# A change to a kernel

A Trainium2 kernel in raw Bass. Each change is traced through the code before it is run; then its result is given, and at the end why.

## The inputs

From the reference program:

~~~python
D_MODEL = 1024
BATCH = 1
SEQ = 256
DEPTH = 2
GRID_W = 64
CTX_LEN = 256
N_MIXERS = 2
MIXER_ATTN = 0
MIXER_POOL = 1
N_HEADS = 8
HEAD_DIM = 64
V_DIM = 2 * HEAD_DIM
QK_WIDTH = N_HEADS * 2 * HEAD_DIM
V_WIDTH = N_HEADS * V_DIM
ROPE_BASE = 10000.0
ROPE_PAIRS_PER_AXIS = HEAD_DIM // 4
POOL_WINDOWS = (2, 4, 8, 16)
N_POOL_GROUPS = len(POOL_WINDOWS)
POOL_GROUP = D_MODEL // N_POOL_GROUPS
D_FF = -(-8 * D_MODEL // (3 * 256)) * 256
Q_BLOCK = 128
ALPHA = (2.0 * DEPTH) ** 0.25
BETA = (8.0 * DEPTH) ** -0.25
LN_EPS = 1e-5
N_MOD = 6
N_ATTN_LAYERS = (DEPTH + 1) // 2
N_POOL_LAYERS = DEPTH // 2
DEPTH_2 = 1
NORM_EPS = 1e-6
REL_BUCKETS = 32
REL_MAX_DIST = 2048
A_HEADS = 8
A_IDX_HEADS = 4
A_IDX_DIM = 64
A_TOPK_MAX = 256
B_HEADS = 8
B_KV_HEADS = 2
B_GROUP = B_HEADS // B_KV_HEADS
B_CMP_LEN = 32
B_CMP_STRIDE = 16
B_SEL_LEN = 64
B_SEL_TOPK_MAX = 16
B_WINDOW = 512
B_Q_BLOCK = 64
C_GROUPS = ((128, 1), (512, 4), (2048, 16))
C_HEADS_PER_GROUP = 4
C_PAD = 2048
def setup_inputs(seed=0):
    out = dict(first_inputs(seed))
    for name, value in second_inputs(seed + 1).items():
        if name != "x":
            out[name + "_2"] = value
    return out
def setup_inputs(seed=0):
    import zlib
    import numpy as np
    out = dict(_drawn_inputs(seed))
    spreads = {}
    factors = {'b_mod': 4.26,
     'attn_lambda': 8.0,
     'attn_subln_g': 22.889,
     'pool_scale': 20.444,
     'qk_norm_g_2': 3.462}
    for name, (base, spread) in spreads.items():
        noise = np.random.default_rng([zlib.crc32(name.encode()), seed]).standard_normal(out[name].shape)
        drawn = base * np.exp(spread * noise) if base else spread * noise
        out[name] = jnp.asarray(drawn.astype(out[name].dtype))
    for name, factor in factors.items():
        out[name] = (out[name] * factor).astype(out[name].dtype)
    return out
~~~

## The kernel

This version passes the check below. Parts that the changes do not touch are left out, as marked.

~~~python
from contextlib import ExitStack
import numpy as np
import concourse.bass as bass
from concourse import mybir
F32 = mybir.dt.float32
F32R = mybir.dt.float32r
ALU = mybir.AluOpType
ACT = mybir.ActivationFunctionType
AX = mybir.AxisListType.X
P = 128
SEQ = 256
TT = SEQ // P
D = 1024
KC = D // P
NB = 512
# ... lines 16 to 69 left out
def shape_constants():
    t = np.arange(SEQ)
    inv = np.power(np.float32(10000.0), -np.arange(16, dtype=np.float32) / np.float32(16))
    row = np.repeat(np.arange(SEQ // GRID_W, dtype=np.float32), GRID_W)
    col = np.tile(np.arange(GRID_W, dtype=np.float32), SEQ // GRID_W)
    ang = np.concatenate([row[:, None] * inv, col[:, None] * inv], axis=-1).astype(np.float32)
# ... lines 76 to 82 stand in the diff
    cmp_mask = np.where(cend[None, :] <= t[:, None], 0.0, NEG).reshape(TT, P, N_CMP)
    cmp_mask = cmp_mask.transpose(1, 0, 2).reshape(P, -1)
    table = np.concatenate([np.eye(P), rope_cos, causal, cmp_mask], axis=1).astype(np.float32)
    d = SEQ - 1 - np.arange(SROW)
    n = np.maximum(d, 0)
    exact = BUCKETS // 2
    nf = np.maximum(n, 1).astype(np.float32)
    large = exact + (np.log(nf / np.float32(exact)) / np.float32(np.log(MAX_DIST / exact))
                     * np.float32(BUCKETS - exact)).astype(np.int32)
    bucket = np.where(n < exact, n, np.minimum(large, BUCKETS - 1))
    onehot = ((bucket[None, :] == np.arange(BUCKETS)[:, None]) & (d >= 0)).astype(np.float32)
    rowmask = np.zeros((REL_HEADS, SROW), np.float32)
# ... lines 95 to 97 left out
    pool = np.zeros((len(POOL_WINDOWS), SEQ, SEQ), np.float32)
    for g, w in enumerate(POOL_WINDOWS):
        lo, hi = np.clip(t - w // 2, 0, SEQ), np.clip(t + w - w // 2, 0, SEQ)
        inside = (t[:, None] >= lo[None, :]) & (t[:, None] < hi[None, :])
        pool[g] = inside / (hi - lo)[None, :].astype(np.float32) - np.eye(SEQ)
# ... lines 103 to 109 stand in the diff
    out = []
    def add(key, w, kg, chunks, lo, hi, at=None):
        at = kg * PK if at is None else at
        src = w[at * P:(at + chunks) * P, lo:hi].rearrange("(c p) n -> p c n", p=P)
# ... lines 114 to 143 left out
    for kind, nb, br, kg in DENSE:
        key = dense_key(kind, nb, br) + (kg,)
# ... lines 146 to 157 left out
def build(nc, a, out, scratch):
    panels = w_panels(a)
    panel_at = {key: i for i, (key, *_) in enumerate(panels)}
    with ExitStack() as ctx:
        def sb(name, cols, parts=P):
            return ctx.enter_context(nc.sbuf_tensor(name, [parts, cols], F32))
        def sem(name):
            return ctx.enter_context(nc.semaphore(name))
        def v3(ap, a_):
            return ap.rearrange("p (a b) -> p a b", a=a_)
# ... lines 168 to 180 left out
        big = sb("big", 16384)
# ... lines 182 to 186 left out
        y_tok = sb("y_tok", TT * D)[:].rearrange("p (t n) -> p t n", t=TT)
# ... lines 188 to 210 left out
        srow, mod_rows = srow_raw[0:REL_HEADS, :], srow_raw[:, 0:D // 4]
        posT = sb("posT", 32)
        lam = sb("lam", 8)
# ... lines 214 to 220 stand in the diff
        ffT = [v3(p_[:], FC) for p_ in ff_parts]
        whole = v3(big[:, 6144:10240], KC)
        lat_whole = v3(big[:, 6144:6144 + KC * SEQ], KC)
        shift_sums = v3(big[:, 11264:13312], KC)
        pool_m = v3(big[:, 13312:15360], TT * 4)
        pscale = big[:, 15360:16384]
        pooledT = v3(big[:, 2048:4096], KC)
# ... lines 228 to 231 left out
        prob = [aux[:, 9216 + NB * i:9216 + NB * i + NB] for i in range(6)] + \
               [big[:, 10240 + NB * i:10240 + NB * i + NB] for i in range(2)]
        aT = v3(y_tok[:, 1, :], 2)
        o_rows = [y_tok[:, 0, 0:NB], y_tok[:, 0, NB:2 * NB], big[:, 11264:11264 + NB], aT[:, 0, :]]
        z = v3(big[:, 0:TT * ZW], TT)
        ft = v3(big[:, TT * ZW:TT * ZW + 28 * SEQ], 28)
# ... lines 238 to 240 left out
        y_flat = y_tok.rearrange("p t n -> p (t n)")
# ... lines 242 to 263 left out
        colsrc, possrc, oh_sb, rm_sb, rel_sb = (
            big[0:N_COLS, 0:P], big[0:32, 128:256], big[0:32, 256:640], big[0:REL_HEADS, 640:1024],
            big[0:32, 1024:1024 + REL_HEADS])
        lam_in = v3(big[:, 1100:1356], 4)
        lnsrc = big[0:8 * KC, 1356:1356 + P]
        banks_raw = ctx.enter_context(nc.psum_tensor("bank", [P, 8 * NB], F32))
        psum = [banks_raw[:, NB * i:NB * i + NB] for i in range(8)]
        filled = [sem(f"bank_filled{i}") for i in range(8)]
        emptied = [sem(f"bank_emptied{i}") for i in range(8)]
        w_landed = [sem(f"w_landed{i}") for i in range(RING)]
        w_used = sem("w_used")
        w_hi, w_lo, w_lo_mix, h_hi = sem("w_hi_by_act"), sem("w_lo_by_dve"), sem("mix_lo_by_pool"), sem("h_hi_done")
        odd_whole = sem("odd_chunks_whole")
        w_hi_first = sem("w_hi_first_by_dve")
        mod_landed = [sem(f"mod_landed{i}") for i in range(MODS)]
        mod_acc = sem("mod_acc")
        tokens_landed = [sem(f"tokens_landed{q}") for q in range(QUARTERS)]
        w_first_landed = [sem(f"w_first_half_landed{i}") for i in range(RING)]
# ... lines 282 to 287 stand in the diff
        rows_landed, poolm_landed, psc_landed = sem("rows_landed"), sem("pool_m_landed"), sem("pscale_landed")
        srow_done, srow_stored, bias_landed = sem("srow_done"), sem("srow_stored"), sem("bias_landed")
        consts_done, csil_done = sem("consts_done"), sem("csil_done")
        dve_step = sem("dve_step")
        rope_done, x_done, g1_used, g2_used, ln_used = (
            sem("rope_done"), sem("x_done"), sem("g1_used"), sem("g2_used"), sem("ln_rows_used"))
        var_done, rstd_done = sem("var_done"), sem("rstd_done")
        nmax_done, probs_done, o_done = sem("nmax_done"), sem("probs_done"), sem("o_done")
        sq_done, x_gained, mix_done = sem("sq_done"), sem("x_gained"), sem("mix_done")
        x_pooled = sem("x_pool_input")
        ssq_done, y_centred, xn_first = sem("x_squares_done"), sem("y_centred_by_act"), sem("xn_first_tile")
        mean_done = sem("first_tile_mean")
        gate_scaled, pool_w_gated = sem("pool_gate_row"), sem("pool_w_gated")
        xn_done, dup_done, k_normed = sem("xn_done"), sem("dup_done"), sem("k_normed")
        z_sq_used = sem("z_squares_used")
        xc_done, ckd_done = sem("xc_done"), sem("ckd_done")
        rel_used, l_done, exp2_done, p_done = (
            sem("rel_used"), sem("logits_done"), sem("exp2_done"), sem("p_done"))
        cmp_l_done, cmp_exp_done, cmp_p_done, spread_done, v_spread_done = (
            sem("cmp_logits_done"), sem("cmp_exp_done"), sem("cmp_p_done"), sem("spread_done"), sem("v_spread_done"))
        low_copied = sem("low_halves_copied_by_act")
        out_stored = sem("out_stored")
# ... lines 310 to 318 left out
        rest_loads = [
            (lnsrc[0:4 * KC, :], a["ln_g"].rearrange("l k (n p) -> (l k n) p", p=P)),
            (lnsrc[4 * KC:8 * KC, :], a["ln_b"].rearrange("l k (n p) -> (l k n) p", p=P)),
            (possrc, a["nsa_cmp_pos_2"][0].rearrange("v (l j) d -> (v l) (j d)", j=2)),
            (oh_sb, a["const_onehot"]),
            (rm_sb, a["const_rowmask"]),
# ... lines 325 to 330 stand in the diff
                 "dense": (0, 1, 2, 3), "pairs": (2, 3, 5, 6, 0, 1), "pre": (4, 5, 6, 7), "score": (4, 5, 6, 7), "out": (4, 5),
                 "tables": (3,)}
        turn = {name: 0 for name in POOLS}
        def turned(stage, ch):
# ... lines 335 to 337 left out
        def result(eng, key):
            b, n = where[key]
            eng.wait_ge(filled[b], n)
            return psum[b]
        def empties(ins, key):
            ins.then_inc(emptied[where[key][0]], 1)
        def wait_emptied(eng, key):
            b, n = where[key]
            eng.wait_ge(emptied[b], n)
# ... lines 347 to 534 left out
        def _(pe):
            released = [0]
            next_panel = [0]
            def take(key, pool="gemm"):
                b = POOLS[pool][turn[pool] % len(POOLS[pool])]
                turn[pool] += 1
                if uses[b]:
                    pe.wait_ge(emptied[b], uses[b])
                uses[b] += 1
                where[key] = (b, uses[b])
                return psum[b]
            def fills(ins, key):
                ins.then_inc(filled[where[key][0]], 1)
# ... lines 548 to 560 left out
            def mm(o, l, r, start, stop, **kw):
                return nc.tensor.matmul(o, l, r, start=start, stop=stop, **kw)
# ... lines 563 to 695 left out
            def mod_columns_first(n, pool):
# ... lines 697 to 700 left out
                fills(ins, ("modcol", n))
            def mod_sums(comp):
                pe.wait_ge(mod_acc, 2 * turn_of[comp] + 2)
                if mod_is_row(comp):
                    for half in range(2):
                        bank = take(("mod", comp, half), "misc")
                        fills(mm(bank[:, :], ones[:, :], modacc[:, half, :], True, True), ("mod", comp, half))
                elif comp in IN_TWO_STEPS:
                    bank = take(("mod", comp, 0), "misc")
                    for q in range(4):
                        ins = mm(bank[32 * q:32 * q + 32, 0:D // 4], ones[:, 0:32],
                                 modacc_raw[:, q * (D // 4):(q + 1) * (D // 4)], True, True)
                    fills(ins, ("mod", comp, 0))
                else:
                    bank = take(("mod", comp, 0), "misc")
                    for j in range(KC):
                        ins = mm(bank[:, j:j + 1], modacc_raw[:, j * P:(j + 1) * P], ones[:, 0:1], True, True)
                    fills(ins, ("mod", comp, 0))
            def mod_columns(comp):
                wait_emptied(pe, ("mod", comp, 0))
                bank = take(("mod", comp, 1), "misc")
                for s in range(2):
                    ins = mm(bank[:, 4 * s:4 * s + 4], mod_rows[:, s * P:(s + 1) * P], quarter4[:, :], True, True)
                fills(ins, ("mod", comp, 1))
            def x_transposes_by_tile(stage, version, pools, idle):
                keep_busy(*idle)
                for tt in range(TT):
                    for ch in range(KC):
                        if ch % PK == 0:
                            pe.wait_ge(xn_done if tt else xn_first, 2 * version + 1 + ch // PK)
                        key = turned(stage, ch)
                        if tt == 0 and ch % 2 == 0:
                            take(key, pools[ch // PK])
                        part = turned_part(psum[where[key][0]], ch)
                        ins = nc.tensor.transpose(part[:, tt * P:(tt + 1) * P], y_tok[:, tt, ch * P:(ch + 1) * P], ident)
                        if tt == TT - 1 and ch % 2:
                            fills(ins, key)
# ... lines 738 to 744 left out
            def ffn_block_in_pairs(name, nb):
                sides = [(half * 256 + s * P, (name, side, s, nb)) for half, side in enumerate("gu") for s in range(2)]
                def chunks(w, key, lo, kg, cs_):
                    bank = psum[where[key][0]]
                    for c in cs_:
                        mm(bank[:, :], w[0][:, c, lo:lo + P], h_pair[:, kg * PK + c, :],
                           kg == 0 and c == 0, False, skip_group_check=True)
                        ins = mm(bank[:, SEQ:], w[1][:, c, lo:lo + P], hT[0][:, kg * PK + c, :],
                                 False, kg == 1 and c == PK - 1, skip_group_check=True)
                    return ins
                for kg in range(2):
                    w = panel((name + "_in", nb, kg), True, kg == 1)
                    if kg == 0:
                        for part, cs_ in by_half((name + "_in", nb, kg), 0, PK):
                            for lo, key in sides:
                                if part == 0:
                                    take(key, PAIR_POOL[name])
# ... lines 762 to 764 left out
                    else:
                        for lo, key in sides:
                            ins = chunks(w, key, lo, kg, range(PK))
                            fills(ins, key)
# ... lines 769 to 771 left out
            def ffn(name):
                for nb in range(FNB):
# ... lines 774 to 778 left out
                    banks = [take((name, "g", nb), PAIR_POOL[name]), take((name, "u", nb), PAIR_POOL[name])]
                    for kg in range(2):
# ... lines 781 to 786 left out
                        if nb == 0:
                            for c, wx, hx, head, end in sweeps(name + "_h", (name + "_in", nb, kg),
                                                               range(kg * PK, kg * PK + PK),
                                                               lambda c: (turned(name + "_h", c),)):
                                for half in range(2):
                                    for s in range(2):
                                        lo = half * 256 + s * P
                                        ins = mm(banks[half][:, s * 256:s * 256 + 256], w[wx][:, c - kg * PK, lo:lo + P],
                                                 hT[hx][:, c, :], head and kg == 0 and s == 0, end and kg == 1,
                                                 skip_group_check=True)
                                    if end and kg == 1:
                                        fills(ins, (name, "gu"[half], nb))
                        else:
                            for half in range(2):
# ... lines 801 to 803 left out
                                if kg == 1:
                                    fills(ins, (name, "gu"[half], nb))
# ... lines 806 to 809 left out
            def tokens(ch, pool):
                pe.wait_ge(tokens_landed[ch // 2], 32)
                transposes(("pre", ch), [t_[:, tt, ch * P:(ch + 1) * P] for t_ in (y_tok, x_tok) for tt in range(TT)],
                           pool)
            def small_tables():
                pe.wait_ge(rest_landed, 16 * N_REST_LOADS)
                bank = take("tables", "tables")
                nc.tensor.transpose(bank[:, 0:8 * KC], lnsrc, ident[0:8 * KC, 0:8 * KC])
                nc.tensor.transpose(bank[:, 64:96], possrc, ident[0:32, 0:32])
                fills(mm(bank[0:REL_HEADS, 96:96 + SROW], rel_sb, oh_sb, True, True), "tables")
            pe.wait_ge(consts_done, 1)
            for _ in range(18):
                mm(psum[0][:, 0:P], ones[:, :], ones[:, :], True, True)
# ... lines 823 to 832 left out
            def keys(hg, kg, j):
# ... lines 834 to 836 left out
                if kg == 0:
                    take(("K", h), "dense")
                bank = psum[where[("K", h)][0]]
# ... lines 840 to 842 left out
                if kg == 1:
                    fills(ins, ("K", h))
                if j == 3:
                    release(key, ins, ("K", h) if kg == 1 else None)
            def queries(hg, kg, between=None):
                key = ("qkv", hg, kg)
                w = panel(key)
                for pr in range(2):
                    if kg == 0:
                        take(("Q", 2 * hg + pr), "out" if hg == 0 else "dense")
                    bank = psum[where[("Q", 2 * hg + pr)][0]]
# ... lines 854 to 859 left out
                    if kg == 1:
                        fills(ins, ("Q", 2 * hg + pr))
                    if pr == 0 and between is not None:
                        between()
                release(key, ins, ("Q", 2 * hg + 1) if kg == 1 else None)
            def vals(hg, kg, tt):
# ... lines 866 to 868 left out
                if kg == 0:
                    take(("V", hg, tt), "dense")
                bank = psum[where[("V", hg, tt)][0]]
                for c in range(PK):
                    ins = product(bank, token_tile(hcT, kg * PK + c, tt), [x[:, c, :] for x in held["v"]],
                                  kg == 0 and c == 0, kg == 1 and c == PK - 1)
                if kg == 1:
# ... lines 876 to 893 stand in the diff
                             True, True), ("S", u, m))
            def turn_probs(u):
                pe.wait_ge(probs_done, u + 1)
                transposes(("PT", u), [prob[u % 8][:, kb * P:(kb + 1) * P] for kb in range(4)], "misc")
            def values(u):
                hg, qt, j = UNITS0[u]
                h = 4 * hg + j
                if u % 4 == 0:
                    take(("O", u // 4), "out")
# ... lines 903 to 906 left out
                for kb in range(4):
                    ins = mm(o[:, j * P:(j + 1) * P], probs_turned(u)[:, kb * P:(kb + 1) * P],
                             v_tok[:, kb, h * P:(h + 1) * P], kb == 0, kb == 3)
                if u % 4 == 3:
                    fills(ins, ("O", u // 4))
            def keys_quarter(q):
                i, half = opening_panels(q)[0]
                w = [panel_part(i, 0), panel_part(i, 1)]
                for x, y in ((0, 0), (1, 0), (0, 1)):
                    if x:
                        wait_lo(pe, i, half)
                    for ch in (2 * q, 2 * q + 1):
# ... lines 919 to 923 left out
                        for h in range(4):
                            if (ch, x, y) == (0, 0, 0):
                                take(("K", h), "dense")
                            ins = mm(psum[where[("K", h)][0]], w[x][:, ch % PK, h * P:(h + 1) * P], hcT[y][:, ch, :],
                                     (ch, x, y) == (0, 0, 0), (ch, x, y) == (KC - 1, 0, 1))
                            if (ch, x, y) == (KC - 1, 0, 1):
                                fills(ins, ("K", h))
                if half == 0:
                    release_first_half(("qkv", 2, q // 2), ins)
                else:
                    release(("qkv", 2, q // 2), ins, ("K", 3) if q == QUARTERS - 1 else None)
            def queries_quarter(q, between=None):
# ... lines 936 to 939 left out
                for pr in range(2):
                    if q == 0:
                        take(("Q", pr), "out")
                    bank = psum[where[("Q", pr)][0]]
# ... lines 944 to 949 left out
                    if q == QUARTERS - 1:
                        fills(ins, ("Q", pr))
# ... lines 952 to 955 left out
                else:
                    release(("qkv", 0, q // 2), ins, ("Q", 1) if q == QUARTERS - 1 else None)
            def next_tokens(q):
                mod_columns_first(q, "misc")
                for ch in (2 * q, 2 * q + 1):
                    tokens(ch, "misc")
            def first_keys_and_queries():
                keep_busy("dense", 4)
                for q in range(QUARTERS):
                    keys_quarter(q)
                    if q < QUARTERS - 1:
                        mod_rows_first(q + 1, "misc")
                        queries_quarter(q, lambda: next_tokens(q + 1))
# ... lines 969 to 976 stand in the diff
                    if i == 1:
                        mod_sums(2)
                    if i % 2 == 1:
# ... lines 980 to 985 left out
                        mod_sums(3)
                    if i == 7:
                        mod_columns(3)
# ... lines 989 to 1004 stand in the diff
                    scores(8 * hg + u + 1)
                    for i in (u + 2, u + 3):
                        vals(hg, i // 4, i % 4)
# ... lines 1008 to 1021 left out
            def wo_by_sweeps(kg, tts):
                key = ("wo", 0, kg)
                w = held["o", 0] = panel(key, False)
                for wx, hx in ((0, 0), (1, 0)):
                    if wx:
                        wait_lo(pe, panel_at[key])
                    for c in range(PK):
                        if not wx:
                            pe.wait_ge(h_hi, HIGHS_BEFORE["oT"] + 2 * kg + c // 2 + 1)
                        for tt in tts:
                            if kg == 0 and (wx, c) == (0, 0):
                                take(("wo", 0, tt), "dense")
                            mm(psum[where[("wo", 0, tt)][0]], token_tile(hT, kg * PK + c, tt)[0], w[wx][:, c, :],
                               kg == 0 and (wx, c) == (0, 0), False)
                for tt in tts:
                    for c in range(PK):
                        if tt == 0:
                            wait_emptied(pe, ("oT", 2 * kg + c // 2))
                        ins = mm(psum[where[("wo", 0, tt)][0]], token_tile(hT, kg * PK + c, tt)[1], w[0][:, c, :],
                                 False, kg == 1 and c == PK - 1)
                    if kg == 1:
                        fills(ins, ("wo", 0, tt))
                if len(tts) == TT:
                    release(key, ins, ("wo", 0, TT - 1) if kg == 1 else None)
            def wo(nb, kg, tt):
                if tt == 0:
                    held["o", nb] = panel(("wo", nb, kg))
                if kg == 0:
                    take(("wo", nb, tt), "dense")
# ... lines 1051 to 1054 left out
                if kg == 1:
                    fills(ins, ("wo", nb, tt))
# ... lines 1057 to 1075 left out
            o_transposes(1, "misc")
# ... lines 1077 to 1080 left out
            x_transposes_by_tile("ffn0_h", 0, ("out", "misc"), ("misc", 10))
            ffn("ffn0")
            keep_busy("misc", 4)
            pe.wait_ge(poolm_landed, 16)
            for kt in range(TT):
                for ch in range(KC):
                    if ch % PK == 0:
                        pe.wait_ge(xn_done if kt else xn_first, 3 + ch // PK)
                    if kt == 0:
                        take(("pl", ch), "gemm" if ch < len(POOLS["gemm"]) else "misc")
                    bank = psum[where[("pl", ch)][0]]
                    lo, hi = POOL_REACH[kt]
                    ins = mm(bank[:, lo:hi], y_tok[:, kt, ch * P:(ch + 1) * P],
                             pool_m[:, kt * 4 + ch // 2, lo:hi], kt == 0, kt == TT - 1, skip_group_check=True)
                    if kt == TT - 1:
                        fills(ins, ("pl", ch))
            w, = panel(("pool", 0, 0))
            pe.wait_ge(pool_w_gated, 1)
            for tt in range(TT):
                for nb in range(2):
                    for ch in range(PK * nb, PK * nb + PK):
                        wait_emptied(pe, ("pl", ch))
                    bank = take(("poolw", nb, tt))
                    for g in (2 * nb, 2 * nb + 1):
                        for c in range(2):
                            ins = mm(bank[:, (g % 2) * 256:(g % 2) * 256 + 256],
                                     pooledT[:, 2 * g + c, tt * P:(tt + 1) * P], w[:, 2 * g + c, :],
                                     c == 0, c == 1)
                    fills(ins, ("poolw", nb, tt))
            release(("pool", 0, 0), ins, ("poolw", 1, TT - 1))
            x_transposes_by_tile("ffn1_h", 2, ("gemm", "misc"), ("misc", 12))
            ffn("ffn1")
            x_transposes_by_tile("z_h", 3, ("gemm", "misc"), ("misc", 10))
            dense_w = {}
            def dense_piece(piece, pool):
# ... lines 1116 to 1119 left out
                if kg == 0:
                    take(key + (tt,), pool)
# ... lines 1122 to 1134 left out
                if last:
                    fills(ins, key + (tt,))
                if tt == TT - 1:
                    release(key + (kg,), ins, key + (tt,) if last else None)
            def scores2(u, pool):
# ... lines 1140 to 1145 left out
                for half, s in order:
# ... lines 1147 to 1149 left out
                    if b not in banks:
                        banks[b] = take(("S2", u, b), pool)
                    ends[b] = mm(banks[b][:, lo:lo + nk], ft[rows, qb, qt * P:(qt + 1) * P], ft[rows, kb, 0:nk],
                                 True, True)
                for b, ins in ends.items():
                    fills(ins, ("S2", u, b))
# ... lines 1156 to 1162 left out
            def values2(u):
# ... lines 1164 to 1166 left out
                if at == 0:
                    take(key, "O2")
                bank = psum[where[key][0]]
                outs = [bank[half * HD:(half + 1) * HD, at * P:(at + 1) * P] for half in range(2)]
                if kind == "B":
# ... lines 1172 to 1174 left out
                    for half in range(2):
                        mm(outs[half], v_spread[:, pr // 2, 2 * (pr % 2) + half, :], pcT[:, qt, :], True, False)
                for i in range(prob_chunks(u)):
                    wait_emptied(pe, ("PT2", u, i))
                for s in range(segs):
                    for kb in range(nkb):
                        for half in range(2):
                            b = (half * segs + s) * nkb + kb
                            col = value_column(kind, 2 * pr + half, s)
                            ins = mm(outs[half], z[:, kb, col:col + HD],
                                     probs_turned2(u, b // 4)[:, b % 4 * P:(b % 4 + 1) * P],
                                     kind != "B" and s == 0 and kb == 0, s == segs - 1 and kb == nkb - 1)
                if at == 3:
                    fills(ins, key)
            def cmp_scores():
                wait_emptied(pe, "kcT")
                banks = [take(("cmpS", half), "cmp") for half in range(2)]
                for qt in range(TT):
                    for i in range(4):
                        for half in range(2):
                            rows = slice(half * HD, (half + 1) * HD)
                            lo = (qt * 4 + i) * 16
                            ins = mm(banks[half][:, lo:lo + N_CMP], ft[rows, 8 + i, qt * P:(qt + 1) * P],
                                     kcT[rows, i // 2, :], True, True)
                            if qt == TT - 1 and i == 3:
                                fills(ins, ("cmpS", half))
            def cmp_values():
                pe.wait_ge(spread_done, 1)
                fills(mm(take("v_rows", "cmp")[:, 0:2 * HD], spread, cmp_k[:, 2 * P:], True, True), "v_rows")
# ... lines 1204 to 1211 left out
            def index_scores(qt):
# ... lines 1213 to 1215 left out
                for j in range(2):
                    rows = slice(j * HD, (j + 1) * HD)
                    bank = take(("I", qt, j), "z")
                    for pr in range(2):
                        ins = mm(bank[:, pr * 256:pr * 256 + nk], ft[rows, 5 + pr, qt * P:(qt + 1) * P],
                                 ft[rows, 7, 0:nk], True, True)
                    fills(ins, ("I", qt, j))
# ... lines 1223 to 1225 left out
            def compress():
                w, = panel(("cmp", 0, 0))
                pe.wait_ge(xc_done, 1)
                bank = take("cmp", "z")
                for l in range(16):
                    for i in range(4):
                        ins = mm(bank[32 * i:32 * i + N_CMP, 0:HD], xc[:, i, l, :], w[:, i // 2 * 16 + l, :],
                                 l == 0, l == 15)
                fills(ins, "cmp")
# ... lines 1235 to 1258 left out
            held = tuple(where[turned("z_h", ch)][0] for ch in range(0, KC, 2))
            POOLS["z"] = tuple(b for b in range(8) if b not in held) + held
            for nb, (lo, hi) in enumerate(Z_BLOCKS[:Z_BESIDE]):
                gemm("z", lambda tt, c: token_tile(hT, c, tt), range(TT), nb, hi - lo, HALVES,
                     inputs=lambda c: (turned("z_h", c),), pool="z")
# ... lines 1264 to 1302 left out
            def mixed_transposes(half):
                pe.wait_ge(mix_done, half + 1)
                for ch in range(PK * half, PK * half + PK, 2):
                    transposes(turned("mixed", ch), [y_tok[:, tt, c * P:(c + 1) * P] for c in (ch, ch + 1)
# ... lines 1307 to 1310 left out
            gemm_by_tile("w_out", lambda tt, c: token_tile(hT, c, tt), HALVES, lambda c: (turned("mixed", c),), pool="mixA",
# ... lines 1312 to 1316 left out
        def _(act):
# ... lines 1318 to 1323 left out
            def highs(stage, dst, func, kw=lambda ch: {}, chunks=range(KC)):
                for lo in range(chunks[0], chunks[-1] + 1, PK):
                    for ch in range(lo, lo + PK):
                        part = turned_part(result(act, turned(stage, ch)), ch)
                        nc.scalar.activation(dst[:, ch, :], part, func, **kw(ch)).then_inc(h_hi, 1)
                    if func == ACT.Identity:
                        for ch in range(lo + 1, lo + PK, 2):
                            part = turned_part(psum[where[turned(stage, ch)][0]], ch)
# ... lines 1332 to 1334 left out
            def row_load(dst, src, sem_):
                act.dma_start(dst, src.partition_broadcast(P)).then_inc(sem_, 16)
            def bias_row(dst, l, comp, sem_):
                row_load(dst, a["b_mod"][l, comp * D:(comp + 1) * D], sem_)
# ... lines 1339 to 1345 left out
            for dst, src in small_loads:
                act.dma_start(dst, src).then_inc(cols_landed, 16)
            act.wait_ge(c_landed, 32)
            nc.scalar.activation(cs[:, 0:16].rearrange("p (j c) -> p c j", c=2), cs_in, ACT.Silu).then_inc(csil_done, 1)
# ... lines 1350 to 1356 stand in the diff
                centred[0] += 1
                act.wait_ge(mean_done, centred[0])
                y = y_tok[:, 0, :]
                nc.scalar.activation(y, y, ACT.Identity, bias=neg_mean).then_inc(y_centred, 1)
                act.wait_ge(rstd_done, ROOTS_BEFORE_TILES + 2 * n + 1)
                act.wait_ge(y_centred, centred[0])
                for half in range(2):
                    y = y_tok[:, 0, half * NB:half * NB + NB]
# ... lines 1365 to 1392 left out
                    act.wait_ge(lam_sum, 1)
                    nc.scalar.activation(lam[:, 2:4], lam[:, 0:2], ACT.Exp).then_inc(lam_exp, 1)
            def key_copy(h):
                empties(nc.scalar.activation(kT[:, h, :], result(act, ("K", h))[:, :], ACT.Copy), ("K", h))
# ... lines 1397 to 1402 stand in the diff
            def exps(u):
                act.wait_ge(nmax_done, u + 1)
                if u >= 8:
# ... lines 1406 to 1411 left out
                for m, dst in enumerate((prob[u % 8], tmp[:, u % 2, :])):
                    o = NMIN + 2 * (u % 4) + m
                    s = (SUM0, SUM1)[m] + u
                    empties(nc.scalar.activation(dst, result(act, ("S", u, m))[:, :], ACT.Exp,
# ... lines 1416 to 1427 left out
            def scores_out(hg):
# ... lines 1429 to 1439 left out
                    o_highs(0)
                value_copy(hg, 2)
                value_copy(hg, 3)
# ... lines 1443 to 1454 stand in the diff
            scores_out(0)
            for u in range(4):
                probs_copy(u)
            split_to(8)
            key_copy(4)
            squares(0)
            probs_copy(4)
            probs_copy(5)
            key_copy(5)
            key_copy(6)
# ... lines 1465 to 1474 stand in the diff
                probs_copy(u)
            split_to(14)
            probs_copy(12)
# ... lines 1478 to 1487 left out
            row_load(big[:, 11264:13312], a["const_pool_sums"], rows_landed)
# ... lines 1489 to 1546 left out
            for tt in range(TT):
                split_to(last_panel("z", 1) + tt)
                act.wait_ge(x_done, tt + 1)
                nc.scalar.activation(y_tok[:, tt, :], x_tok[:, tt, :], ACT.Square,
# ... lines 1551 to 1615 left out
            def pair_out(u):
                key, at = out_group(u)
                if at == 3:
                    src = result(act, key)[:, :]
                    dst = out_high(u // 4)
                    src = src.rearrange("p (t n q) -> p t n q", t=TT, n=2) if UNITS2[u][0] == "C" else v3(src, 4)
                    nc.scalar.activation(dst, src, ACT.Copy, scale=0.5).then_inc(pair_hi, 1)
# ... lines 1623 to 1685 left out
        def _(dve):
            steps = [0]
            V = nc.vector
            def step(ins):
                ins.then_inc(dve_step, 1)
                steps[0] += 1
# ... lines 1692 to 1701 left out
            def lows(stage, dst, shift=None, scale=None, chunks=range(KC)):
                assert highs[0] == HIGHS_BEFORE[stage] + chunks[0]
                for ch in chunks:
                    key = turned(stage, ch)
# ... lines 1706 to 1714 left out
                    hi = dst[0][:, ch, :].bitcast(F32)
                    if shift is not None:
                        ins = V.tensor_tensor(dst[1][:, ch, :], full, hi, ALU.subtract)
                    elif scale is not None:
                        ins = V.scalar_tensor_tensor(dst[1][:, ch, :], part, scale(ch), hi, ALU.mult, ALU.subtract)
                    else:
                        ins = V.tensor_tensor(dst[1][:, ch, :], part, hi, ALU.subtract)
# ... lines 1722 to 1820 left out
            def mod_finish(comp):
                if mod_is_row(comp):
                    for half in range(2):
                        cols_ = slice(half * NB, half * NB + NB)
                        bank = result(dve, ("mod", comp, half))
                        dst = (g1row if comp % 6 == 2 else g2row)[:, cols_]
                        dve.wait_ge(g_landed[comp % 6], 16 * (comp // 6 + 1))
                        empties(V.tensor_tensor(dst, bank[:, :], dst, ALU.add), ("mod", comp, half))
# ... lines 1829 to 1864 left out
            def turn_pair(kind, pr):
                buf = (kT[:, 2 * pr:2 * pr + 2, SEQ:] if kind == "K" else qT[:, 2 * pr:2 * pr + 2, :])
                t = v3(tmp[:, 0, :], 2)
                if pr == 0 and kind == "K":
                    dve.wait_ge(turn_landed, 32)
# ... lines 1870 to 1878 stand in the diff
                dve.wait_ge(rope_done, ropes[0])
            ropes = [0]
            def maxima(u):
                result(dve, ("S", u, 0))
# ... lines 1883 to 1936 left out
                        o_lows(0)
                split_to(first + 3)
                combine(8 * hg + 7)
# ... lines 1940 to 1947 stand in the diff
            mod_finish(2)
            mod_product(2)
            mod_product(3)
# ... lines 1951 to 1959 left out
            turn_pair("K", 2)
            turn_pair("K", 3)
# ... lines 1962 to 1965 left out
            turn_pair("Q", 2)
            turn_pair("Q", 3)
# ... lines 1968 to 1978 left out
            def residual_piece(stage, gate, nb, tt):
                sl = slice(nb * NB, nb * NB + NB)
                y = y_tok[:, tt, sl]
# ... lines 1982 to 2026 left out
            def normalise_second():
                for half in range(2):
                    y = y_tok[:, 1, half * NB:half * NB + NB]
# ... lines 2030 to 2036 left out
            def affine(dst, tt, gain_row, bias_row):
                step(V.scalar_tensor_tensor(dst, y_tok[:, tt, :], mean(tt), gain_row, ALU.subtract, ALU.mult))
                settle()
                return V.scalar_tensor_tensor(dst, dst, rstd(tt), bias_row, ALU.mult, ALU.add)
            def x_from_normalised(ln, signal=None, between=None, tiles=range(TT)):
# ... lines 2042 to 2044 left out
                for tt in tiles:
                    step(V.tensor_tensor(x_tok[:, tt, :], y_tok[:, tt, :], ln_rows[:, 0, :], ALU.mult))
# ... lines 2047 to 2067 left out
            def whole_halves(name, side, nb):
                lows_read[0] += 1
                dve.wait_ge(low_copied, lows_read[0])
                dst = v3(gate_sum if side == "g" else up_sum, 2)
                empties(V.tensor_tensor(dst, both_banks(name, side, nb)[:, :, 0:SEQ], dst, ALU.add), (name, side, 0, nb))
# ... lines 2073 to 2530 left out
        def _(pool):
# ... lines 2532 to 2541 left out
            def inverse_root(src, dst, exponent):
                roots[0] += 1
                pool.wait_ge(var_done, roots[0])
                nc.gpsimd.tensor_tensor(dst, src, exponent, ALU.pow).then_inc(rstd_done, 1)
# ... lines 2546 to 2603 left out
        def _(sp):
            def row_load(dst, src, sem_):
                sp.dma_start(dst, src.partition_broadcast(P)).then_inc(sem_, 16)
# ... lines 2607 to 2656 left out
~~~

## The check

Each version is built for the chip and then run in the instruction-level simulator with its race detector on. The run must end, and the outputs must be finite and agree with the reference within bounds. A version can fail by a data race, a semaphore race, a deadlock, NaN or inf, wrong values, a read of memory that it has not written, or a refusal by the build. The simulator fills memory that was never written with NaN and refuses most reads of bytes that still belong to an earlier tile.

## Change 1, to the kernel above

~~~diff
--- before.py
+++ after.py
@@ -76,7 +76,6 @@
     cos, sin = np.cos(ang), np.sin(ang)
     rope_cos = np.concatenate([cos, cos, cos, cos], 1).T
     rope_sin = np.concatenate([-sin, sin, -sin, sin], 1).T
-    swap = np.eye(P)[np.arange(P) ^ 32]
     dist = P + np.arange(P)[:, None] - np.arange(SEQ)[None, :]
     causal = np.where(dist >= 0, 0.0, NEG)
     cend = np.arange(N_CMP) * CMP_STRIDE + CMP_LEN - 1
@@ -103,7 +102,7 @@
     sums = pool.astype(np.float64).sum(1).astype(np.float32)
     sums = np.repeat(sums, KC // len(POOL_WINDOWS), axis=0).reshape(-1)
     pool = pool.reshape(len(POOL_WINDOWS), TT, P, SEQ).transpose(2, 1, 0, 3)
-    turned = np.ascontiguousarray(np.concatenate([swap, rope_sin], axis=1).astype(np.float32))
+    turned = np.ascontiguousarray(rope_sin.astype(np.float32))
     return {"const_table": table, "const_turn": turned, "const_onehot": onehot, "const_rowmask": rowmask,
             "const_pool": np.ascontiguousarray(pool.reshape(P, -1)).astype(np.float32), "const_pool_sums": sums}
 def w_panels(a):
@@ -214,7 +213,9 @@
         qT = v3(big[:, 0:2048], HEADS)
         kT = v3(big[:, 2048:6144], HEADS)
         v_tok = v3(big[:, 6144:10240], 4)
-        swap, rope_sin = big[:, 11776:11904], big[:, 11904:12160]
+        rope_sin = big[:, 11904:12160]
+        turn_bufs = [big[:, 10240 + NB * i:10240 + NB * i + NB] for i in range(2)]
+        query_turn_bufs = [y_tok[:, 0, NB * i:NB * i + NB] for i in range(2)]
         h_pair = h_both[:].rearrange("p (c m) -> p c m", c=KC)
         hT = [h_pair[:, :, x * SEQ:x * SEQ + SEQ] for x in range(2)]
         hcT = [v3(p_[:], KC) for p_ in (hc_hi, hc_lo)]
@@ -282,6 +283,7 @@
         c_landed, rest_landed, whole_done = sem("c_landed"), sem("rest_landed"), sem("even_chunks_whole")
         table_landed, cols_landed, lam_landed = sem("table_landed"), sem("cols_landed"), sem("lam_landed")
         turn_landed = sem("rope_turn_landed")
+        swap_landed = {(kind, pr): sem(f"swapped_{kind}{pr}_landed") for kind in "KQ" for pr in range(4)}
         ln_landed, g_landed = sem("ln_landed"), {2: sem("g1_bias_landed"), 5: sem("g2_bias_landed")}
         lam_sum, lam_exp, gates_done = sem("lam_sum"), sem("lam_exp"), sem("gates_done")
         pair_hi = sem("pair_out_hi")
@@ -325,6 +327,8 @@
             (rel_sb, a["rel_bias_2"]),
         ]
         block = ctx.enter_context(nc.Block())
+        def turn_buffer(kind, pr):
+            return (query_turn_bufs if (kind, pr) in (("Q", 0), ("Q", 1)) else turn_bufs)[pr % 2]
         uses, where = [0] * 8, {}
         POOLS = {"gemm": (0, 1, 2, 3, 4, 5), "misc": (6, 7), "z": (0, 1, 2, 3), "side": (4, 5, 6, 7), "unit": (0, 1, 4, 5, 6), "mix": (2, 3), "O2": (7,),
                  "unitA": (1, 4, 0), "mixA": (5, 6, 2, 3), "cmp": (6, 7, 7), "mixed": (0, 1, 4, 7),
@@ -876,18 +880,11 @@
                     fills(ins, ("V", hg, tt))
                 if tt == 3:
                     release(key, ins, ("V", hg, tt) if kg == 1 else None)
-            def swap_keys(pr):
-                for h in (2 * pr, 2 * pr + 1):
-                    wait_emptied(pe, ("K", h))
-                pe.wait_ge(turn_landed, 32)
-                fills(mm(v3(take(("swapK", pr), "misc"), 2), swap, kT[:, 2 * pr:2 * pr + 2, SEQ:], True, True), ("swapK", pr))
-            def swap_queries(pr):
-                wait_emptied(pe, ("Q", pr))
-                fills(mm(v3(take(("swapQ", pr), "misc"), 2), swap, qT[:, 2 * pr:2 * pr + 2, :], True, True), ("swapQ", pr))
+            TURNS_NEEDED = ((2, 4), (7, 8))
             def scores(u):
                 hg, qt, j = UNITS0[u]
                 h = 4 * hg + j
-                pe.wait_ge(rope_done, 4 * hg + 3 + j // 2)
+                pe.wait_ge(rope_done, TURNS_NEEDED[hg][j // 2])
                 for m in range(2):
                     rows = slice(m * HD, (m + 1) * HD)
                     fills(mm(take(("S", u, m), "score"), qT[rows, h, qt * P:(qt + 1) * P], kT[rows, h, :],
@@ -969,8 +966,6 @@
                     else:
                         queries_quarter(q)
                 next_panel[0] = RING
-                swap_keys(0)
-                swap_keys(1)
             def second_keys_and_queries():
                 for i in range(8):
                     keys(1, i // 4, i % 4)
@@ -989,16 +984,12 @@
                 queries(1, 0)
                 values(6)
                 values(7)
-                swap_keys(2)
-                swap_keys(3)
                 queries(1, 1)
                 mod_sums(4)
             def values_and_scores(hg):
                 vals(hg, 0, 0)
                 if hg == 1:
                     mod_columns(4)
-                swap_queries(2 * hg)
-                swap_queries(2 * hg + 1)
                 vals(hg, 0, 1)
                 for u in (0, 2, 4):
                     scores(8 * hg + u)
@@ -1350,7 +1341,7 @@
             for dst, src in rest_loads:
                 act.dma_start(dst, src).then_inc(rest_landed, 16)
             act.dma_start(lam_in, a["attn_lambda"][0].partition_broadcast(P)).then_inc(lam_landed, 16)
-            act.dma_start(big[:, 11776:12160], a["const_turn"]).then_inc(turn_landed, 16)
+            act.dma_start(rope_sin, a["const_turn"]).then_inc(turn_landed, 16)
             act.dma_start(table[:, P:], a["const_table"][:, P:]).then_inc(turn_landed, 16)
             centred = [0]
             def normalise_first(n):
@@ -1397,6 +1388,16 @@
             def query_copy(pr):
                 empties(nc.scalar.activation(qT[:, 2 * pr:2 * pr + 2, :], v3(result(act, ("Q", pr))[:, :], 2), ACT.Copy,
                                              scale=-HD ** -0.5), ("Q", pr))
+            def swap_pair(kind, pr):
+                src = kT[:, 2 * pr:2 * pr + 2, SEQ:] if kind == "K" else qT[:, 2 * pr:2 * pr + 2, :]
+                dst = v3(turn_buffer(kind, pr), 2)
+                for key in ((("K", 2 * pr), ("K", 2 * pr + 1)) if kind == "K" else (("Q", pr),)):
+                    wait_emptied(act, key)
+                if pr >= 2:
+                    act.wait_ge(rope_done, (1, 3)[pr % 2] if kind == "K" else 3 + pr)
+                for b in range(4):
+                    act.dma_start(dst[32 * b:32 * b + 32], src[32 * (b ^ 1):32 * (b ^ 1) + 32])\
+                        .then_inc(swap_landed[kind, pr], 16)
             def value_copy(hg, tt):
                 empties(nc.scalar.activation(v_tok[:, tt, hg * NB:hg * NB + NB], result(act, ("V", hg, tt))[:, :],
                                              ACT.Copy), ("V", hg, tt))
@@ -1443,12 +1444,17 @@
                 exps(8 * hg + 6)
                 split_to(first + 3)
                 exps(8 * hg + 7)
-            for h in range(3):
-                key_copy(h)
+            key_copy(0)
+            key_copy(1)
+            swap_pair("K", 0)
+            key_copy(2)
             split_to(4)
+            query_copy(0)
+            swap_pair("Q", 0)
             key_copy(3)
-            query_copy(0)
             query_copy(1)
+            swap_pair("K", 1)
+            swap_pair("Q", 1)
             act.wait_ge(srow_done, 1)
             act.dma_start(scratch, srow[:, :].unsqueeze(1).broadcast_to([REL_HEADS, P, SROW])).then_inc(srow_stored, 16)
             split_to(5)
@@ -1465,10 +1471,14 @@
             probs_copy(6)
             probs_copy(7)
             key_copy(7)
+            swap_pair("K", 2)
+            swap_pair("K", 3)
             split_to(10)
             squares(1)
             query_copy(2)
+            swap_pair("Q", 2)
             query_copy(3)
+            swap_pair("Q", 3)
             split_to(11)
             scores_out(1)
             for u in range(8, 12):
@@ -1870,9 +1880,9 @@
                 sin2 = rope_sin.unsqueeze(1).broadcast_to([P, 2, SEQ])
                 cos2 = rope_cos.unsqueeze(1).broadcast_to([P, 2, SEQ])
                 settle()
-                empties(V.tensor_tensor(t, v3(result(dve, ("swap" + kind, pr))[:, :], 2), sin2, ALU.mult), ("swap" + kind, pr))
+                dve.wait_ge(swap_landed[kind, pr], 64)
+                step(V.tensor_tensor(t, v3(turn_buffer(kind, pr), 2), sin2, ALU.mult))
                 step(V.tensor_tensor(buf, buf, cos2, ALU.mult))
-                wait_emptied(dve, ("swap" + kind, pr))
                 settle()
                 V.tensor_tensor(buf, buf, t, ALU.add).then_inc(rope_done, 1)
                 ropes[0] += 1
@@ -1940,8 +1950,8 @@
             mod_product(0)
             split_to(4)
             turn_pair("K", 0)
+            turn_pair("Q", 0)
             turn_pair("K", 1)
-            turn_pair("Q", 0)
             turn_pair("Q", 1)
             split_to(5)
             maxima_and_mixes(0, 1)
~~~

### Trace

**Step 1. The hunks in order.**
- `shape_constants`: the `swap` matrix is dropped; `const_turn` becomes `rope_sin` alone, [128, 256].
- Buffers: `rope_sin` stays at big 11904:12160. `turn_bufs` are big 10240:10752 and 10752:11264; `query_turn_bufs` are the two halves of `y_tok[:, 0, :]`.
- Eight semaphores `swap_landed[kind, pr]`; a selector `turn_buffer`.
- PE: `swap_keys` and `swap_queries` go, with eight takes from "misc" (banks 6, 7) and their waits. `scores` waits by `TURNS_NEEDED = ((2, 4), (7, 8))`.
- ACT: the table DMA is narrowed; `swap_pair` (four DMAs) is added; opening copies are reordered.
- DVE: `turn_pair` reads SBUF instead of PSUM; opening order becomes K0, Q0, K1, Q1.

**Step 2. Is the permutation the same?** The old matrix was `np.eye(P)[np.arange(P) ^ 32]`, symmetric, so row p of the result was row p^32. The DMAs write `dst[32 * b:32 * b + 32]` from `src[32 * (b ^ 1):...]`: b=0 takes 32..63, b=1 takes 0..31, b=2 takes 96..127, b=3 takes 64..95. That is p^32. Source and destination are [32, 2, 256] float32, partitions come from dim 0, the last dim is contiguous, and nothing is cast, so issue from ACT is legal. `kT` is [128, 8, 512], so `SEQ:` gives 256 columns.

**Step 3. Is the constant consistent?** `rope_sin` is four [256, 32] blocks side by side, transposed: [128, 256]. The destination 11904:12160 has 256 columns. Two DMAs still add to `turn_landed`, 32 in all. The PE wait on 32 is gone, but the PE no longer reads that range, and DVE keeps `dve.wait_ge(turn_landed, 32)` at K0. Later turns follow it in queue order.

**Step 4. Does the data reach DVE in order?** For K0, ACT runs `key_copy(0)`, `key_copy(1)`, then `wait_emptied(act, key)` on both, so the copies have completed before the DMAs are issued. Each DMA adds 16: 4 × 16 = 64, and `dve.wait_ge(swap_landed[kind, pr], 64)` is the complete sum. The Trainium skill's DMA page warns that intermediate counts of transfers sharing a semaphore prove nothing; only the full total is awaited here. Each (kind, pr) has its own semaphore and is used once. DVE's in-place `buf * cos2` comes after that wait, so the DMAs have finished reading `src`.

**Step 5. DVE's internal dependencies.** The removed `empties` / `wait_emptied` pair ordered the write of `t` before the final add. Now `step(...)` on both multiplies and `settle()` cover both before `V.tensor_tensor(buf, buf, t, ALU.add)`. The next turn's overwrite of `tmp` follows `dve.wait_ge(rope_done, ropes[0])`. Both multiply inputs start at partition 0, as the region is all 128 partitions.

**Step 6. Counts on `rope_done`.** DVE order gives K0=1, Q0=2, K1=3, Q1=4, K2=5, K3=6, Q2=7, Q3=8. Heads 0, 1 wait for 2: K0 and Q0. Heads 2, 3 wait for 4. In group 1, heads 4, 5 wait for 7 and heads 6, 7 for 8. All match. The order also implies the copy of columns 0:256 of `kT`, since the swap waited for it.

**Step 7. Reuse of `turn_bufs`.** K2 takes buffer 0, last read by K0, and waits for 1. K3 takes buffer 1, read by K1 at 3, and waits for 3. Q2 waits for 3+2=5, K2's turn; Q3 waits for 6, K3's. Q0 and Q1 use `y_tok`. All four reuses are ordered.

**Step 8. Do `turn_bufs` clash with `prob[6]` and `prob[7]`?** They are the same bytes. `exps(6)` follows `nmax_done` 7, which DVE gives after its opening turns, so K0 and K1 are consumed. `swap_pair("K", 2)` and `("K", 3)` come after `probs_copy(6)`, `probs_copy(7)` on ACT; those need the transposes filled, so the PE has read both buffers. `exps(14)` and `exps(15)` need scores that waited for 8. Closed at both ends.

**Step 9. `y_tok` tile 0.** At the start it holds tokens. Q0's copy needs the Q0 bank filled in the last quarter; every `next_tokens` transpose precedes it on the PE, whose matmuls complete in program order. `o_rows[0]` and `[1]` share these bytes, but group 0's outputs need unit 3's scores, which waited for 4. `y_flat` and views of `big` stand partly in left-out lines; beyond the uses named here and in step 8, no printed line uses either region in that interval.

**Step 10. What did the removed PE work protect?** The bank waits on K and Q before the swap are repeated on ACT. The misc takes go in adjacent pairs, so the rotation over two banks keeps its parity elsewhere. `take` still waits on `uses[b]`, and `where` is filled by the PE body. The next keys take dense banks through that wait too.

**Step 11. Does the new ACT order deadlock?** ACT now does `query_copy(0)` before `key_copy(3)`. PE fills K0..K3 in `keys_quarter(3)`, then Q0, Q1 in the "out" banks, without needing K3 emptied. DVE passes `split_to(4)` before K0, and ACT reaches its own `split_to(4)` after issuing K0's swap with nothing owed by K0's turn. Later, ACT's wait for 5 before Q2's swap needs DVE's K2; both K swaps, `split_to(10)` and `squares(1)` are ahead of it on ACT. DVE lines 1951 to 1959 before K2 are left out; a demand there for `split_to(11)` would close a cycle, but no printed line makes it.

**Step 12. Late reuse of `rope_sin`.** `row_load(big[:, 11264:13312], ...)` is issued after group 1's `exps`, whose scores waited for rope 8, so every DVE read of it is finished.

**Step 13. Weighing.** No printed line gives a race, a wrong count or a cycle. The riskiest access is the K2/K3 swap into the bytes of `prob[6]` and `prob[7]`, closed by `probs_copy(6)` and `probs_copy(7)` ahead of it. The remaining doubt is unseen users of big 10240:11264 and of `y_tok` in the opening, and DVE's unseen lines. The forecast is that this version passes.

Verdict before the run: it passes the check (chance of passing: 80 in 100).

### Result

The version passed the check.

## Why change 1 passed

A near version failed with a data race:

~~~text
RaceCondition: Single-core race (core 0)
WRITE(y_tok) without proper synchronization with prior op READ(y_tok) which is PE instruction #541, but this WRITE is only synchronized with PE instructions through #524. The current op is SDMA packets on HWDGE queue of Activation (qActDynamicHW) engines 0,1,2,3,4,5,6,7,8,9,10,11,12,13,14,15 (#35 on engine 0).
Prior Instruction I-749 :  PE Matmult wait:S[bank_emptied3]>=3 out=[dt.float32@bank_set+2560:[[4096, 128], [1, 128]]] in=[dt.float32@big_set+6144:[[16384, 128], [1, 128]], dt.float32@y_tok_set+1024:[[2048, 128], [1, 128]]] start_tensor_calc=True stop_tensor_calc=False tile_size=(128, 128) tile_position=(0, 0) 
[cut]
~~~

From that version to this one:

~~~diff
--- before.py
+++ after.py
@@ -215,5 +215,5 @@
         v_tok = v3(big[:, 6144:10240], 4)
         rope_sin = big[:, 11904:12160]
-        turn_bufs = [y_tok[:, 1, NB * i:NB * i + NB] for i in range(2)]
+        turn_bufs = [big[:, 10240 + NB * i:10240 + NB * i + NB] for i in range(2)]
         query_turn_bufs = [y_tok[:, 0, NB * i:NB * i + NB] for i in range(2)]
         h_pair = h_both[:].rearrange("p (c m) -> p c m", c=KC)
@@ -1395,5 +1395,5 @@
                     wait_emptied(act, key)
                 if pr >= 2:
-                    act.wait_ge(rope_done, (3, 4)[pr % 2] if kind == "K" else 3 + pr)
+                    act.wait_ge(rope_done, (1, 3)[pr % 2] if kind == "K" else 3 + pr)
                 for b in range(4):
                     act.dma_start(dst[32 * b:32 * b + 32], src[32 * (b ^ 1):32 * (b ^ 1) + 32])\
@@ -1468,9 +1468,9 @@
             probs_copy(5)
             key_copy(5)
-            swap_pair("K", 2)
             key_copy(6)
             probs_copy(6)
             probs_copy(7)
             key_copy(7)
+            swap_pair("K", 2)
             swap_pair("K", 3)
             split_to(10)
~~~

The easiest place to break was K2's swap reusing bytes that the attention of group 0 still reads. Here `turn_bufs` are big 10240:10752 and 10752:11264, the same bytes as `prob[6]` and `prob[7]`. Their last PE readers are the transposes of units 6 and 7. ACT runs `probs_copy(6)` and `probs_copy(7)`, which need those transposes finished, before `swap_pair("K", 2)` and `swap_pair("K", 3)`. The waits `(1, 3)` on `rope_done` cover the earlier DVE reads by K0 and K1, and 4 x 16 = 64 on `swap_landed` covers the arrival.

In the near version buffer 0 was `y_tok[:, 1, 0:512]`, which is `aT[:, 0, :]`, and K2's swap stood straight after `key_copy(5)`. The message shows a PE matmul reading y_tok at element 1024, with big at 6144 (`v_tok`, head 0) and output at 2560, bank 5: a `values` product of group 0, likely `values(4)`. An Activation-queue DMA, likely K2's, wrote those bytes while synchronised with PE only through #524, not #541. A `rope_done` wait says nothing about that read. The rule comes from the message: the DMA's issuer must be ordered after the bytes' last PE reader. The near version's effect on a chip was not run.

The trace in hindsight. The forecast was right. Step 8 decided it: it matched `turn_bufs` to `prob[6]` and `prob[7]` and placed K2 and K3 behind `probs_copy(6)` and `probs_copy(7)`. Steps 9 and 11 rested partly on left-out lines: other users of `y_tok` in the opening, and the DVE lines before K2. The pass settles both for the simulator: no unseen user raced and no `split_to(11)` demand closed a cycle. Step 9 met `o_rows` on tile 0; the bytes that hurt the near version were `aT` on tile 1, which this version's swaps do not write.

To carry over. When a PSUM result is replaced by a DMA into borrowed SBUF, list every tensor that shares those bytes and find, ahead of the DMA on its issuing queue, a wait or an explicit drain that covers the last reads and writes of each, by PE or any other engine; a wait on the buffer's own previous use is not enough.
